# A change to a kernel

A Trainium2 kernel in raw Bass. Each change is traced through the code before it is run; then its result is given, and at the end why.

## The inputs

From the reference program:

~~~python
D_MODEL = 1024
BATCH = 1
SEQ = 512
DEPTH = 1
MLA_HEADS = 8
MLA_Q_LORA = 256
MLA_KV_LORA = 128
MLA_NOPE = 64
MLA_ROPE = 32
MLA_V = 64
MLA_QK = MLA_NOPE + MLA_ROPE
MLA_WIDTH = MLA_HEADS * MLA_V
ROPE_THETA = 10000.0
FOX_HEADS = 8
FOX_HEAD_DIM = 64
FOX_WIDTH = FOX_HEADS * FOX_HEAD_DIM
Q_BLOCK = 128
IN_SPLIT_SIZES = (MLA_Q_LORA, MLA_KV_LORA, MLA_ROPE, FOX_WIDTH, FOX_WIDTH, FOX_WIDTH, FOX_HEADS, D_MODEL, D_MODEL)
IN_COLS = MLA_Q_LORA + MLA_KV_LORA + MLA_ROPE + 3 * FOX_WIDTH + FOX_HEADS + 2 * D_MODEL
N_EXPERTS = 64
N_GROUPS = 8
TOPK_GROUPS = 4
TOP_K = 6
D_EXPERT = 256
D_SHARED = 256
ROUTED_SCALE = 2.5
EXPERT_BLOCK = 128
N_MOD = 6
NORM_EPS = 1e-6
NEG_INF = -1e30
HEAD_DIM = 64
H_NSA = 4
H_DIL = 6
H_SB = 6
DIL_PAIRS = ((128, 1), (512, 4), (2048, 16))
N_DIL_GROUPS = len(DIL_PAIRS)
H_PER_DIL = H_DIL // N_DIL_GROUPS
CMP_LEN = 32
CMP_STRIDE = 16
CMP_HIDDEN = 128
SEL_BLOCK = 64
SEL_TOPK = 16
WIN_NSA = 512
D_FF = 4 * D_MODEL
RMS_EPS = 1e-6
def setup_inputs(seed=0):
    out = dict(first_inputs(seed))
    for name, value in second_inputs(seed + 1).items():
        if name != "x":
            out[name + "_2"] = value
    return out
def setup_inputs(seed=0):
    import zlib
    import numpy as np
    out = dict(_drawn_inputs(seed))
    spreads = {}
    factors = {'g_mix_norm': 3.141,
     'g_q_lat': 8.0,
     'g_kv_lat': 6.682,
     'norm_mix_2': 4.624,
     'norm_mlp_2': 3.387,
     'qk_gain_nsa_2': 8.0,
     'qk_gain_dil_2': 8.0,
     'cmp_pe_2': 2.871}
    for name, (base, spread) in spreads.items():
        noise = np.random.default_rng([zlib.crc32(name.encode()), seed]).standard_normal(out[name].shape)
        drawn = base * np.exp(spread * noise) if base else spread * noise
        out[name] = jnp.asarray(drawn.astype(out[name].dtype))
    for name, factor in factors.items():
        out[name] = (out[name] * factor).astype(out[name].dtype)
    return out
~~~

## The kernel

This version passes the check below. Parts that the changes do not touch are left out, as marked.

~~~python
from contextlib import ExitStack, contextmanager
import concourse.bass as bass
from concourse import mybir
F32 = mybir.dt.float32
F32R = mybir.dt.float32r
BF16 = mybir.dt.bfloat16
I32 = mybir.dt.int32
U32 = mybir.dt.uint32
ACT = mybir.ActivationFunctionType
ALU = mybir.AluOpType
AX = mybir.AxisListType
P = 128
# ... lines 13 to 28 left out
BLOCKS = S * TOPK // P + E
ROUTED_SCALE = 2.5
H_NSA, H_DIL, H_SB = 4, 6, 6
N_CMP = (S - 32) // 16 + 1
W2 = 2956
C2_KV, C2_G, C2_B, C2_C = 256, 640, 652, 1804
D_CAT = 768
FF = 4 * D
class Chain:
    def __init__(self, eng, sem):
        self.eng, self.sem, self.base, self.n = eng, sem, 0, 0
    def __call__(self, ins):
        self.n += 1
        ins.then_inc(self.sem, 1)
        self.eng.wait_ge(self.sem, self.base + self.n)
class Ctx:
    def __init__(self, nc, ctx):
        self.nc, self.ctx, self.stage_sems = nc, ctx, []
    def sem(self, name):
        self.stage_sems.append(self.nc.alloc_semaphore(name))
        return self.stage_sems[-1]
    @contextmanager
    def stage(self):
        with ExitStack() as st:
            yield st
        self.nc.clear_and_free_semaphores(self.stage_sems)
        self.stage_sems = []
        self.nc.all_engine_barrier()
    def sb(self, name, shape, dt=F32, ctx=None):
        return (ctx or self.ctx).enter_context(self.nc.sbuf_tensor(name, shape, dt))
    def dram(self, name, shape, dt=F32):
        return self.nc.dram_tensor(name, shape, dt).ap()
def bcast_rows(row, n):
    return row.broadcast_to([P, n])
def split_product(nc, out, left, right, start, stop):
    for i, (a, b) in enumerate(((0, 0), (0, 1), (1, 0))):
        mm = nc.tensor.matmul(out, left[a], right[b], start=start and i == 0, stop=stop and i == 2)
    return mm
def low_part(nc, dst, x, high):
# ... lines 68 to 95 stand in the diff
    return [cols[:, a, k, c0:c1] for a in range(2)]
def setup_stage(g, io):
    nc = g.nc
    NS = 2 * D // 512
    with g.stage() as st:
        w = g.sb("modw", [P, NS, KD, 512], ctx=st)
        ccol = g.sb("ccol", [P, 2, KD], ctx=st)
        cond = g.sb("cond", [P, KD, P], ctx=st)
        maskf = g.sb("maskf", [P, 5, 512], ctx=st)
        s_c = g.sem("c_loaded")
        s_const = g.sem("const_loaded")
        s_w = [g.sem(f"modw_loaded{i}") for i in range(NS)]
        s_sig = g.sem("cond_sigmoid")
        s_cond = g.sem("cond_ready")
        s_ps = g.sem("mod_psum_ready")
        s_dve = g.sem("setup_dve_steps")
        wmod = io["w_mod"][0].rearrange("(k p) n -> p k n", p=P)
        block = st.enter_context(nc.Block())
        @block.sync
        def _(sp):
            sp.dma_start(ccol[:, 0, :], io["c"].rearrange("a (k p) -> p (a k)", p=P),
                         allow_slow_non_contiguous=True).then_inc(s_c, 16)
            for i in range(NS):
                sp.dma_start(w[:, i], wmod[:, :, i * 512:i * 512 + 512]).then_inc(s_w[i], 16)
        @block.gpsimd
        def _(pool):
            pool.dma_start(g.mod[:, 0:2 * D], bcast_rows(io["b_mod"][:, 0:2 * D], 2 * D)).then_inc(s_const, 16)
            pool.dma_start(g.ident[:], io["const_ident"]).then_inc(s_const, 16)
            pool.dma_start(g.tri[:], io["const_tri"]).then_inc(s_const, 16)
            pool.dma_start(maskf[:], io["const_mask"]).then_inc(s_const, 16)
            pool.dma_start(g.iota[:], io["const_iota"]).then_inc(s_const, 16)
            pool.dma_start(g.ropec[:], io["const_rope"]).then_inc(s_const, 16)
            pool.dma_start(g.x[:], io["x"][0].rearrange("(t p) d -> p t d", p=P)).then_inc(s_const, 16)
        @block.scalar
        def _(act):
            act.wait_ge(s_c, 16)
            nc.scalar.activation(ccol[:, 1, :], ccol[:, 0, :], ACT.Sigmoid).then_inc(s_sig, 1)
        @block.vector
        def _(dve):
# ... lines 135 to 155 left out
class ModRest:
    def __init__(self, g, io, name, first):
        self.g, self.io, self.name, self.slabs = g, io, name, range(first, first + 2 * D, 512)
    def reserve(self, st):
        self.w = self.g.sb(self.name, [P, 2, KD, 512], ctx=st)
        self.s_w = [self.g.sem(f"{self.name}_loaded{i}") for i in range(2)]
# ... lines 162 to 202 left out
def norm_stage(g, name, gain, hT, scale=None, shift=None, h_dram=None, out_x=None):
    nc = g.nc
    with g.stage() as st:
# ... lines 206 to 227 left out
        def _(act):
# ... lines 229 to 233 left out
            if not out_x:
                for b in range(2 * NT):
                    act.wait_ge(s_t, b + 1)
                    k, t = 4 * (b % 2), b // 2
                    nc.scalar.copy(hT[:, 0, k:k + 4, t * P:t * P + P],
                                   g.ps[:, b, :].rearrange("p (k q) -> p k q", k=4)).then_inc(s_hi, 1)
        @block.vector
        def _(dve):
# ... lines 242 to 256 left out
            if not out_x:
                for b in range(2 * NT):
                    dve.wait_ge(s_hi, b + 1)
                    k, t = 4 * (b % 2), b // 2
                    low_part(nc, hT[:, 1, k:k + 4, t * P:t * P + P], g.ps[:, b, :].rearrange("p (k q) -> p k q", k=4),
# ... lines 262 to 272 left out
def turn_stage(g, name, rows, width, cols, dram=None):
    nc = g.nc
    n = width // P
    with g.stage() as st:
# ... lines 277 to 297 left out
        def _(act):
            for k in range(0, n, 2):
                act.wait_ge(s_t, k + 1)
                nc.scalar.copy(cols[:, k, :], g.ps[:, k % 8, :]).then_inc(s_act, 1)
# ... lines 302 to 306 left out
def turn_parts_stage(g, name, rows, width, cols):
    nc = g.nc
    n = width // P
    with g.stage() as st:
# ... lines 311 to 320 left out
        def _(act):
            for k in range(n):
                act.wait_ge(s_t, k + 1)
                nc.scalar.copy(cols[:, 0, k, :], g.ps[:, k, :]).then_inc(s_hi, 1)
        @block.vector
        def _(dve):
            for k in range(n):
                dve.wait_ge(s_hi, k + 1)
                low_part(nc, cols[:, 1, k, :], g.ps[:, k, :], cols[:, 0, k, :])
def project1_stage(g, io, hT, t1):
# ... lines 331 to 334 left out
    with g.stage() as st:
# ... lines 336 to 353 left out
        def evacuate(copy, s, t):
            src = g.ps[:, (s % 2) * 4 + t, :]
            if s == 0:
                return copy(t1["lat"][:, t, :], src[:, 0:416])
            if s == 1:
                return nc.scalar.mul(qk[:, t, :], src, DH ** -0.5) if owner(s, t) == "act" else \
                    nc.vector.tensor_scalar(qk[:, t, :], src, DH ** -0.5, None, ALU.mult)
            if s == 2:
                return copy(qk[:, t, :], src)
            if s == 3:
                return copy(t1["v_fox"][:, t, :], src)
            c = (s - 4) * 512
            return nc.scalar.activation(t1["gates"][:, t, c:c + 512], src, ACT.Sigmoid)
        block = st.enter_context(nc.Block())
        @block.sync
        def _(sp):
            for s, (_, c, width) in enumerate(slabs):
                for half in range(2):
                    w.load(sp, w_in[:, 4 * half:4 * half + 4, c:c + width], 0, 2 * s + half, width)
                if s in (3, 4):
                    for eng_done in (done(s - 2, 1), done(s - 2, 3)):
                        sp.wait_ge(*eng_done)
                    dst = (t1["fq_dram"], t1["fk_dram"])[s - 3].rearrange("(t p) s -> p t s", p=P)
                    sp.dma_start(dst, qk[:]).then_inc(s_st, 16)
            sp.wait_ge(s_st, 32)
        @block.gpsimd
        def _(pool):
            pool.dma_start(small[:, :, 0:8], w_in[:, :, C_FL:C_FL + 8]).then_inc(s_small, 16)
            pool.dma_start(small[:, :, 8:40], w_in[:, :, C_KR:C_KR + 32]).then_inc(s_small, 16)
            pool.dma_start(small[:, :, 40:56], w_in[:, :, C_KR + 16:C_KR + 32]).then_inc(s_small, 16)
            pool.dma_start(small[:, :, 56:72], w_in[:, :, C_KR:C_KR + 16]).then_inc(s_small, 16)
            pool.dma_start(bf[:], io["b_forget"].rearrange("a h -> h a"), allow_slow_non_contiguous=True).then_inc(s_small, 16)
        @block.tensor
        def _(pe):
            for s, (kind, _, width) in enumerate(slabs):
                for half in range(2):
                    q = 2 * s + half
                    w.ready(pe, 0, q)
                    for t in range(NT):
                        if s >= 2 and half == 0:
# ... lines 394 to 399 stand in the diff
                                left, right = w.at(q, j, t * P, t * P + P), parts_of(hT, k)
                            mm = split_product(nc, g.ps[:, (s % 2) * 4 + t, 0:width], left, right, k == 0, k == KD - 1)
                        mm.then_inc(s_ps, 1)
            pe.wait_ge(s_smallp, 2)
            for j, (c, m) in enumerate([(0, 8), (8, 32), (40, 32)]):
                pe.wait_ge(*done(n - 2, j))
                for k in range(KD):
                    mm = split_product(nc, g.ps[0:m, j, :], parts_of(smallp, k, c, c + m), parts_of(hT, k), k == 0, k == KD - 1)
                mm.then_inc(s_ps, 1)
        @block.scalar
        def _(act):
            for half in range(2):
                w.high(act, 0, half, s_ps, 4, slabs[0][2])
            for s in range(n):
                for half in range(2):
                    if s + 1 < n:
                        w.high(act, 0, 2 * s + 2 + half, s_ps, 4, slabs[s + 1][2])
                for t in range(NT):
                    if owner(s, t) == "act":
                        act.wait_ge(s_ps, 8 * s + 4 + t + 1)
                        if s == 2 and t == 0:
                            act.wait_ge(s_st, 16)
                        evacuate(nc.scalar.copy, s, t).then_inc(s_act, 1)
        @block.vector
        def _(dve):
            for half in range(2):
                w.low(dve, 0, half, s_ps, 4, slabs[0][2])
            dve.wait_ge(s_small, 80)
            nc.vector.tensor_copy(smallp[:, 0], small[:]).then_inc(s_smallp, 1)
            dve.wait_ge(s_smallp, 1)
            low_part(nc, smallp[:, 1], small[:], smallp[:, 0]).then_inc(s_smallp, 1)
            for s in range(n):
                for half in range(2):
                    if s + 1 < n:
                        w.low(dve, 0, 2 * s + 2 + half, s_ps, 4, slabs[s + 1][2])
                for t in range(2, NT):
                    if owner(s, t) == "dve":
                        dve.wait_ge(s_ps, 8 * s + 4 + t + 1)
                        if s == 2 and t == 2:
# ... lines 439 to 444 left out
def latent_stage(g, io, t1):
    nc = g.nc
    lat, rope = t1["lat"], t1["rope"]
    with g.stage() as st:
# ... lines 449 to 504 left out
        def _(dve):
# ... lines 506 to 514 left out
            for row, turn in ((0, 0.25), (1, 0.0)):
# ... lines 516 to 523 left out
                last = nc.vector.tensor_scalar(ang[:, row, :], ang[:, row, :], 3.1415925, -3.1415925, ALU.min, ALU.max)
            last.then_inc(s_ang, 1)
# ... lines 526 to 552 left out
def up_stage(g, io, t1):
    nc = g.nc
    MLA_SCALE = 96 ** -0.5
    with g.stage() as st:
# ... lines 557 to 615 left out
        def _(act):
# ... lines 617 to 619 left out
            for m in range(4):
                act.wait_ge(s_ps, 9 + m)
                nc.scalar.copy(kn[:, m, :], g.ps[:, m, :]).then_inc(s_act, 1)
# ... lines 623 to 635 left out
def at_least(eng, sem, base, value):
    if not isinstance(base, int) or base + value > 0:
        eng.wait_ge(sem, base + value)
def turns(eng, heads, body):
    n = heads // 2
    body(0, 0, False)
    if n > 1:
        with eng.Fori(1, n) as i:
            body(i, 8 * i, False)
    body(n, 8 * n, True)
def lagging(base, u, lag, drain):
    if (isinstance(base, int) and base == 0 and u < lag) or (drain and u >= lag):
        return None
    return (u - lag) % 8, u < lag
def fetch_heads(g, eng, heads, q, kk, q_parts, k_parts, s_qk, s_s):
    def fetch(head, j):
        for dst, parts in ((q, q_parts), (kk, k_parts)):
            r = 0
            for src, n, row in parts:
                eng.dma_start(dst[r:r + n, j, :], src[bass.ds(row(head), n), :]).then_inc(s_qk[j], 16)
# ... lines 656 to 658 left out
    with eng.Fori(1, heads // 2) as i:
        for j in range(2):
            eng.wait_ge(s_s, 8 * i - 4 + 4 * j)
            fetch(2 * i + j, j)
def attention_stage(g, name, heads, q_parts, k_parts, v, out, mask, stats=None, beside=None):
# ... lines 664 to 666 left out
    with g.stage() as st:
# ... lines 668 to 727 left out
        def _(act):
            def body(i, base, drain):
                for u in range(8):
# ... lines 731 to 737 left out
                    if (at := lagging(base, u, LT, drain)) is not None:
# ... lines 739 to 741 left out
                        nc.scalar.copy(pt[:, a % 4, 0:a % 4 + 1, :],
                                       g.ps[:, 4 + a % 2, 0:(a % 4 + 1) * P].rearrange("p (b s) -> p b s", s=P)
                                       ).then_inc(s_pt, 1)
            turns(act, heads, body)
        @block.vector
        def _(dve):
            def body(i, base, drain):
                for u in range(8):
                    if not drain:
                        at_least(dve, s_s, base, u + 1)
                        nc.vector.tensor_reduce(stats[:, 0, bass.ds(8 * i + u, 1)], g.ps[:, u % 4, 0:(u % 4 + 1) * P],
                                                AX.X, ALU.max, negate=True).then_inc(s_m, 1)
                    if (at := lagging(base, u, LV, drain)) is not None:
                        a, head = at[0], 2 * i + at[0] // 4 - 2 * at[1]
                        at_least(dve, s_p, base, u - LV + 1)
                        nc.vector.reciprocal(rl[:, a:a + 1], stats[:, 1, bass.ds(8 * i + u - LV, 1)]).then_inc(s_rl, 1)
                        at_least(dve, s_rl, base, u - LV + 1)
                        at_least(dve, s_o, base, u - LV + 1)
                        nc.vector.tensor_scalar(out(a % 4, head), g.ps[:, 6 + a % 2, 0:DH], rl[:, a:a + 1], None,
                                                ALU.mult).then_inc(s_od, 1)
            turns(dve, heads, body)
def merge_stage(g, io, oT, gates, merged):
    nc = g.nc
    with g.stage() as st:
        w = SplitWeights(g, "wo", st)
        part = g.sb("merge_part", [P, 2, 2, 512], ctx=st)
        s_ps = g.sem("merge_ready")
        s_ev = g.sem("merge_evacuated")
        s_dve = g.sem("merge_dve_steps")
        block = st.enter_context(nc.Block())
        @block.sync
        def _(sp):
            for q in range(4):
                n, j = q // 2, q % 2
                src = io[("w_o_mla", "w_o_fox")[j]][0].rearrange("(k p) n -> p k n", p=P)
                w.load(sp, src[:, :, n * 512:n * 512 + 512], 0, q)
        @block.tensor
        def _(pe):
            for q in range(4):
                n, j = q // 2, q % 2
                w.ready(pe, 0, q)
                for t in range(NT):
# ... lines 784 to 789 stand in the diff
        @block.scalar
        def _(act):
            for q in range(4):
                w.high(act, 0, q, s_ps, NT)
        @block.vector
        def _(dve):
            link = Chain(dve, s_dve)
            for q in range(3):
                w.low(dve, 0, q, s_ps, NT)
            for n in range(2):
                for t in range(NT):
                    dve.wait_ge(s_ps, NT * (2 * n + 1) + t + 1)
                    for j in range(2):
                        col = j * D + n * 512
                        ins = nc.vector.tensor_tensor(part[:, t % 2, j, :], g.ps[:, 4 * j + t, :],
                                                      gates[:, t, col:col + 512], ALU.mult)
                        if j == 0:
                            link(ins)
                    link(ins)
                    nc.vector.tensor_tensor(merged[:, t, n * 512:n * 512 + 512], part[:, t % 2, 0, :],
                                            part[:, t % 2, 1, :], ALU.add).then_inc(s_ev, 1)
                if n == 0:
                    w.low(dve, 0, 3, s_ps, NT)
def add_product_stage(g, name, colsT, w_dram, kt, gate=None):
    nc = g.nc
    kh = kt // 2
    w_d = w_dram.rearrange("(k p) n -> p k n", p=P)
    with g.stage() as st:
        w = SplitWeights(g, name + "_w", st, kh)
        part = g.sb(name + "_part", [P, 4, 512], ctx=st)
        s_ps = g.sem(name + "_ready")
        s_dve = g.sem(name + "_dve_steps")
        block = st.enter_context(nc.Block())
        @block.sync
        def _(sp):
            for q in range(4):
                n, c = q // 2, q % 2
                w.load(sp, w_d[:, kh * c:kh * c + kh, n * 512:n * 512 + 512], 0, q)
        @block.tensor
        def _(pe):
            for q in range(4):
                n, c = q // 2, q % 2
                w.ready(pe, 0, q)
# ... lines 833 to 838 stand in the diff
        @block.scalar
        def _(act):
            for q in range(4):
                w.high(act, 0, q, s_ps, NT)
        @block.vector
        def _(dve):
            link = Chain(dve, s_dve)
            for q in range(4):
                w.low(dve, 0, q, s_ps, NT)
            for n in range(2):
                for t in range(NT):
                    xs = g.x[:, t, n * 512:n * 512 + 512]
                    dve.wait_ge(s_ps, NT * (2 * n + 1) + t + 1)
                    if gate is None:
                        nc.vector.tensor_tensor(xs, g.ps[:, 4 * n + t, :], xs, ALU.add)
                    else:
                        link(nc.vector.tensor_tensor(part[:, t, :], g.ps[:, 4 * n + t, :],
                                                     gate[:, n * 512:n * 512 + 512], ALU.mult))
                        nc.vector.tensor_tensor(xs, part[:, t, :], xs, ALU.add)
def dump(g, dst, src, nm):
    nc = g.nc
    with g.stage() as st:
        s_out = g.sem(nm)
        block = st.enter_context(nc.Block())
        @block.sync
        def _(sp):
            sp.dma_start(dst, src).then_inc(s_out, 16)
            sp.wait_ge(s_out, 16)
def block1_mixer(g, io, dbg):
    nc = g.nc
    with ExitStack() as a:
        fq, fk = g.dram("fq_T", [HW, S]), g.dram("fk_T", [HW, S])
        fqa, fka = g.dram("fq_extra", [H1, 2, S]), g.dram("fk_extra", [H1, 2, S])
        qn, kn, qp, kpe = (g.dram(n, [r, S]) for n, r in (("qn_T", HW), ("kn_T", HW), ("qp_T", H1 * ROPE), ("kpe_T", ROPE)))
        t1 = {"fq_dram": fq, "fk_dram": fk, "fqa_dram": fqa, "fka_dram": fka, "qn_dram": qn, "kn_dram": kn,
              "qp_dram": qp, "kpe_dram": kpe}
        gates = t1["gates"] = g.sb("gates", [P, NT, 2 * D], ctx=a)
        with ExitStack() as b:
            t1["v_fox"] = g.sb("v_fox", [P, NT, HW], ctx=b)
# ... lines 878 to 912 left out
def shared_stage(g, io, hT, gate_f):
    nc = g.nc
    with g.stage() as st:
# ... lines 916 to 955 left out
        def _(act):
            for i in range(3):
                act.wait_ge(s_w[i], 16)
                nc.scalar.copy(wp[:, i, 0, :], w[:, i, :]).then_inc(s_hi, 1)
# ... lines 960 to 963 left out
        def _(dve):
            link = Chain(dve, s_dve)
            for i in range(3):
                dve.wait_ge(s_hi, i + 1)
                low_part(nc, wp[:, i, 1, :], w[:, i, :], wp[:, i, 0, :]).then_inc(s_lo, 1)
            for m in range(2):
# ... lines 970 to 974 left out
                low_part(nc, hidp[:, 1, m, :], hid[:, m, :], hidp[:, 0, m, :]).then_inc(s_h, 1)
# ... lines 976 to 981 left out
def route_stage(g, io, hT, r):
    nc = g.nc
    with g.stage() as st:
# ... lines 985 to 1002 left out
        be = g.sb("block_expert", [P, E + 2], ctx=st)
# ... lines 1004 to 1071 left out
        def _(dve):
# ... lines 1073 to 1077 left out
            low_part(nc, wp[:, 1], w[:], wp[:, 0]).then_inc(s_wp, 1)
# ... lines 1079 to 1147 left out
def expert_stage(g, io, r):
# ... lines 1149 to 1151 left out
    KH = KD // 2
    with g.stage() as st:
        raw = g.sb("exp_raw", [P, 2, 3, 2048], ctx=st)
        parts = g.sb("exp_parts", [P, 4, 2, 2048], F32R, ctx=st)
# ... lines 1156 to 1163 left out
        s_raw = [[g.sem(f"expert_{n}_loaded{i}") for i in range(2)] for n in ("first_half", "second_half", "down")]
# ... lines 1165 to 1194 left out
        def steps(eng, body):
            for u in range(UNROLL):
                body(u, u, True, 0)
            with eng.Fori(1, STEPS // UNROLL) as i:
                for u in range(UNROLL):
                    body(UNROLL * i + u, u, False, i)
        def used_steps(eng, step, tail):
            used = used_blocks(eng)
            def body(b, u, first, i):
# ... lines 1204 to 1206 left out
                with eng.If(b + 1 < used):
                    step(b, u, False, i, True)
                with eng.If(b + 1 == used):
                    step(b, u, False, i, False)
                if tail:
                    with eng.If(b == used):
                        tail(b, u, False, i)
            steps(eng, body)
        def used_blocks(eng):
            return eng.value_load(r["n_col"][0:1, 0:1], min_val=24, max_val=BLOCKS)
        def rhs_of(piece, k):
            return [parts[:, piece, a, k * 512:k * 512 + 512] for a in range(2)]
        @block.sync
        def _(sp):
            used = used_blocks(sp)
            def gate_up(b, u, wait):
                e = sp.value_load(r["be_row"][0:1, bass.ds(b, 1)], min_val=0, max_val=E - 1)
                for half in range(2):
# ... lines 1225 to 1227 left out
                    for j, src in enumerate((wg_d, wu_d)):
                        sp.dma_start(raw[:, u % 2, half, 1024 * j:1024 * j + 1024],
                                     src[bass.ds(e, 1), :, 1024 * half:1024 * half + 1024].rearrange("a p n -> p (a n)")
                                     ).then_inc(s_raw[half][u % 2], 16)
            def down(b, u, wait):
# ... lines 1233 to 1236 left out
                sp.dma_start(raw[:, u % 2, C, :], wd_d[bass.ds(e, 1)].rearrange("a p n -> p (a n)")).then_inc(s_raw[C][u % 2], 16)
# ... lines 1238 to 1248 left out
        def _(pool):
# ... lines 1250 to 1289 left out
            for half in range(2):
                pool.wait_ge(s_raw[half][0], ((used + 2) >> 1) * 32)
                pool.wait_ge(s_raw[half][1], ((used + 1) >> 1) * 32)
# ... lines 1293 to 1340 left out
        def free_place(eng, kind, b, first, u):
            if kind == C:
                eng.wait_ge(s_piece, done(B, b, first, u))
            elif kind == B and not (first and u == 0):
                eng.wait_ge(s_piece, done(A, b - 1, first, u - 1))
            elif kind == A and not (first and u < 3):
                eng.wait_ge(s_piece, done(C, b - 3, first, u - 3))
        @block.scalar
        def _(act):
            def high(kind, b, u, first, i):
                act.wait_ge(s_raw[kind][u % 2], (64, 64, 32)[kind] * i + (32, 32, 16)[kind] * (u // 2 + 1))
                free_place(act, kind, b, first, u)
                dst = parts[:, place(kind, u), 0, :]
                src = raw[:, u % 2, kind, :]
                if kind != C:
                    dst = dst.rearrange("p (k j f) -> p j k f", k=KH, j=2)
                    src = src.rearrange("p (j k f) -> p j k f", j=2, k=KH)
                nc.scalar.copy(dst, src).then_inc(s_hi[kind], 1)
            def high_rows(b, u):
                act.wait_ge(s_xt, b + 1)
                nc.scalar.copy(xT[:, u % 2, 0], g.ps[:, 0:2, :].rearrange("p b (k q) -> p (b k) q", k=4)).then_inc(s_xh, 1)
            def copy_y(b, u, first, i, multiplied=None):
# ... lines 1363 to 1366 left out
                nc.scalar.copy(y[:, o, :], g.ps[:, 5:7, :].rearrange("p b n -> p (b n)")).then_inc(s_y, 1)
            def step(b, u, first, i, more):
# ... lines 1369 to 1386 left out
                nc.scalar.copy(hT[:, u % 2, 0], g.ps[:, 4, 0:2 * P].rearrange("p (k q) -> p k q", k=2)).then_inc(s_hh, 1)
            used_steps(act, step, lambda b, u, first, i: copy_y(b, u, first, i, 3 * b))
        @block.vector
        def _(dve):
            def low(kind, b, u, first):
                dve.wait_ge(s_hi[kind], b + 1)
                dst = parts[:, place(kind, u), 1, :]
                high = parts[:, place(kind, u), 0, :]
                src = raw[:, u % 2, kind, :]
                if kind != C:
                    dst = dst.rearrange("p (k j f) -> p j k f", k=KH, j=2)
                    high = high.rearrange("p (k j f) -> p j k f", k=KH, j=2)
                    src = src.rearrange("p (j k f) -> p j k f", j=2, k=KH)
                low_part(nc, dst, src, high).then_inc(s_lo[kind], 1)
            def low_rows(b, u):
                dve.wait_ge(s_xh, b + 1)
                low_part(nc, xT[:, u % 2, 1], g.ps[:, 0:2, :].rearrange("p b (k q) -> p (b k) q", k=4),
                         xT[:, u % 2, 0]).then_inc(s_xl, 1)
            def step(b, u, first, i, more):
# ... lines 1406 to 1424 left out
                low_part(nc, hT[:, u % 2, 1], g.ps[:, 4, 0:2 * P].rearrange("p (k q) -> p k q", k=2),
# ... lines 1426 to 1508 left out
V_SEL, V_WIN, V_GATES, V_DIL, V_SB, V_COLS = 0, 64, 128, 140, 524, 908
Q_NSA, K_SEL, K_WIN, Q_DIL, K_DIL, Q_SB, K_SB, KV_CMP = 0, 4, 5, 6, 12, 18, 24, 30
N_COLS = 32
SPLITS2 = [(0, 256, "qk", Q_NSA * DH), (256, 384, "qk", KV_CMP * DH), (384, 448, "qk", K_SEL * DH), (448, 512, "v", V_SEL),
           (512, 576, "qk", K_WIN * DH), (576, 640, "v", V_WIN), (640, 652, "v", V_GATES), (652, 1036, "qk", Q_DIL * DH),
           (1036, 1420, "qk", K_DIL * DH), (1420, 1804, "v", V_DIL), (1804, 2188, "scaled", Q_SB * DH),
           (2188, 2572, "qk", K_SB * DH), (2572, 2956, "v", V_SB)]
def project2_stage(g, io, hT, qk, vv):
    nc = g.nc
    w_in = io["w_in_2"][0].rearrange("(k p) n -> p k n", p=P)
    groups = [(c, min(512, W2 - c)) for c in range(0, W2, 512)]
    with g.stage() as st:
        w = SplitWeights(g, "win2", st)
        s_ps = g.sem("proj2_ready")
        s_act = g.sem("proj2_act_evacuated")
        s_dve = g.sem("proj2_dve_evacuated")
        block = st.enter_context(nc.Block())
        n = len(groups)
        def pieces(s, t):
            c, width = groups[s]
            bank = g.ps[:, (s % 2) * 4 + t, :]
            out = []
            for c0, c1, kind, d in SPLITS2:
                a, b = max(c, c0), min(c + width, c1)
                if a < b:
                    dst = (vv if kind == "v" else qk)[:, t, d + a - c0:d + b - c0]
                    out.append((dst, bank[:, a - c:b - c], kind == "scaled"))
            return out
        @block.sync
        def _(sp):
            for s, (c, width) in enumerate(groups):
                for half in range(2):
                    w.load(sp, w_in[:, 4 * half:4 * half + 4, c:c + width], 0, 2 * s + half, width)
        @block.tensor
        def _(pe):
            for s, (_, width) in enumerate(groups):
                for half in range(2):
                    q = 2 * s + half
                    w.ready(pe, 0, q)
                    for t in range(NT):
                        if s >= 2 and half == 0:
# ... lines 1550 to 1555 stand in the diff
        @block.scalar
        def _(act):
            for s in range(-1, n):
                for half in range(2):
                    if s + 1 < n:
                        w.high(act, 0, 2 * s + 2 + half, s_ps, 4, groups[s + 1][1])
                for t in range(2 if s >= 0 else 0):
                    act.wait_ge(s_ps, 8 * s + 4 + t + 1)
                    for dst, src, scaled in pieces(s, t):
                        ins = nc.scalar.mul(dst, src, DH ** -0.5) if scaled else nc.scalar.copy(dst, src)
                    ins.then_inc(s_act, 1)
        @block.vector
        def _(dve):
            for s in range(-1, n):
                for half in range(2):
                    if s + 1 < n:
                        w.low(dve, 0, 2 * s + 2 + half, s_ps, 4, groups[s + 1][1])
                for t in range(2, NT if s >= 0 else 2):
                    dve.wait_ge(s_ps, 8 * s + 4 + t + 1)
                    for dst, src, scaled in pieces(s, t):
                        ins = nc.vector.tensor_scalar(dst, src, DH ** -0.5, None, ALU.mult) if scaled else \
                            nc.vector.tensor_copy(dst, src)
                    ins.then_inc(s_dve, 1)
def heads2_stage(g, io, qk, gate_logits, gates):
    nc = g.nc
    NH = Q_SB
    groups = [(Q_NSA, 4, 0), (K_SEL, 1, 1), (K_WIN, 1, 2), (Q_DIL, 6, 3), (K_DIL, 6, 4)]
    with g.stage() as st:
        sq = g.sb("head_squares", [P, NT, NH * DH], ctx=st)
        gn = g.sb("head_gains", [P, 5, DH], ctx=st)
        ss = g.sb("head_stats", [P, 3, NT * NH], ctx=st)
        s_ld = g.sem("head_gains_loaded")
        s_sq = g.sem("head_squared")
        s_ms = g.sem("head_mean_squares")
        s_rt = g.sem("head_roots")
        s_dve = g.sem("heads_dve_steps")
        block = st.enter_context(nc.Block())
        @block.sync
        def _(sp):
# ... lines 1595 to 1625 left out
def attend2_stage(g, io, colsT, vv, gates, catT):
# ... lines 1627 to 1634 left out
    with g.stage() as st:
# ... lines 1636 to 1784 left out
        def _(pe):
# ... lines 1786 to 1806 left out
            def soft_values(u):
# ... lines 1808 to 1813 left out
                if u < DIL:
                    v, first, last = V_DIL + (2 * (u % 3) + half) * DH, u % 3 == 0, u % 3 == 2
                else:
                    v, first, last = (V_SEL, V_WIN)[u % 2], u % 2 == 0, False
                for b in range(n):
                    mm = nc.tensor.matmul(out, vv[:, lo + b, v:v + DH], pt[:, u % 4, b, :], start=first and b == 0,
                                          stop=last and b == n - 1)
# ... lines 1821 to 1906 left out
        def _(act):
# ... lines 1908 to 1918 left out
            def soft_copy(u):
# ... lines 1920 to 1923 left out
                nc.scalar.copy(pt[:, u % 4, 0:n, :], g.ps[:, 2, 0:n * P].rearrange("p (b s) -> p b s", s=P)).then_inc(s_c, 1)
            def out_high(pair):
                act.wait_ge(s_o, PAIR_LAST[pair] + 1)
                nc.scalar.copy(catT[:, 0, (2, 0, 1)[pair], :], g.ps[:, 3, :]).then_inc(s_oh, 1)
            def stick_copy(j, t):
# ... lines 1929 to 1931 left out
                nc.scalar.copy(z[:, j % 2, packed(t)], g.ps[:, 4, 0:(t + 1) * P]).then_inc(s_bz, 1)
# ... lines 1933 to 1941 left out
            def stick_high(pair):
                act.wait_ge(s_bo, NT * (2 * pair + 2))
                nc.scalar.copy(catT[:, 0, 3 + pair, :], g.ps[:, 6, :]).then_inc(s_bh, 1)
            def compressed(k):
# ... lines 1946 to 1954 left out
                if k in range(16, 20):
                    b = k - 16
                    act.wait_ge(s_ct, b + 1)
                    nc.scalar.copy(cpT[:, b, :], g.ps[0:N, 7, :]).then_inc(s_cc, 1)
# ... lines 1959 to 1985 left out
        def _(dve):
# ... lines 1987 to 2013 left out
            def out_low(pair):
                tile = (2, 0, 1)[pair]
                dve.wait_ge(s_oh, pair + 1)
                low_part(nc, catT[:, 1, tile, :], g.ps[:, 3, :], catT[:, 0, tile, :]).then_inc(s_ol, 1)
# ... lines 2018 to 2032 left out
            def stick_low(pair):
                dve.wait_ge(s_bh, pair + 1)
                low_part(nc, catT[:, 1, 3 + pair, :], g.ps[:, 6, :], catT[:, 0, 3 + pair, :]).then_inc(s_bb, 1)
            def compressed(k):
                if k == 2:
                    dve.wait_ge(s_kv, 96)
                    for c in range(2):
                        src = kv[:, c, :].rearrange("p (n b) -> p b n", b=16)
                        for a in range(2):
                            ins = v.tensor_tensor(un[:, c, 8 * a:8 * a + 8, :], src[:, 0:16:2, a:a + N],
# ... lines 2043 to 2104 left out
                        stick_sums(j, at - 8)
                    if at == 16 and j % 2:
                        stick_low(j // 2)
                compressed(k)
                for pair in range(3):
                    if k == PAIR_LAST[pair] + LV:
                        out_low(pair)
def mlp_up_stage(g, io, hT, u):
    nc = g.nc
    TURNS = FF // 1024
    w_up = io["w_up_2"][0].rearrange("(k p) n -> p k n", p=P)
    with g.stage() as st:
        w = SplitWeights(g, "w_up", st)
        s_ps = g.sem("mlp_up_ready")
        s_re = g.sem("relu_ready")
        s_sq = g.sem("square_ready")
        block = st.enter_context(nc.Block())
        def turns_of(eng, body):
            body(0, 0)
            with eng.Fori(1, TURNS) as i:
                body(i, 4 * i)
        def strip(i, c):
            return u[:, bass.ds(8 * i + c, 1), :].rearrange("p a s -> p (a s)")
        @block.sync
        def _(sp):
            def body(i, base):
                for q in range(4):
                    half = q % 2
                    w.load(sp, w_up[:, 4 * half:4 * half + 4, bass.ds(1024 * i + 512 * (q // 2), 512)], base, q)
            turns_of(sp, body)
        @block.tensor
        def _(pe):
            def body(i, base):
                for q in range(4):
                    half = q % 2
                    w.ready(pe, base, q)
                    for m in range(4):
                        c = 4 * (q // 2) + m
                        if half == 0:
# ... lines 2144 to 2149 stand in the diff
            turns_of(pe, body)
        @block.scalar
        def _(act):
            def relus(i, base, grp):
                for m in range(4):
                    c = 4 * grp + m
                    act.wait_ge(s_ps, 4 * base + 8 * grp + 4 + m + 1)
                    nc.scalar.activation(strip(i, c), g.ps[:, c % 8, :], ACT.Relu).then_inc(s_re, 1)
            def body(i, base):
                for grp in range(2):
                    w.high(act, base, 2 * grp, s_ps, 4)
                    w.high(act, base, 2 * grp + 1, s_ps, 4)
                    if grp or not isinstance(base, int):
                        relus(i, base, grp - 1)
            turns_of(act, body)
            relus(TURNS, 4 * TURNS, -1)
        @block.vector
        def _(dve):
            def squares(i, base, grp):
                for m in range(4):
                    c = 4 * grp + m
                    dve.wait_ge(s_re, 2 * base + c + 1)
                    nc.vector.tensor_tensor(strip(i, c), strip(i, c), strip(i, c), ALU.mult).then_inc(s_sq, 1)
            def body(i, base):
                for grp in range(2):
                    w.low(dve, base, 2 * grp, s_ps, 4)
                    w.low(dve, base, 2 * grp + 1, s_ps, 4)
                    if grp or not isinstance(base, int):
                        squares(i, base, grp - 1)
            turns_of(dve, body)
            squares(TURNS, 4 * TURNS, -1)
def mlp_down_stage(g, io, u, out):
    nc = g.nc
    TURNS = FF // P // 8
    w_down = io["w_down_2"][0].rearrange("(k p) n -> p k n", p=P)
    with g.stage() as st:
        w = SplitWeights(g, "w_down", st)
        up = g.sb("hidden2_parts", [P, 2, 2, 4, S], F32R, ctx=st)
        s_uh = g.sem("hidden2_high_ready")
        s_ul = g.sem("hidden2_low_ready")
        s_ps = g.sem("mlp_down_ready")
        s_x = g.sem("x_ready")
        s_out = g.sem("out_stored")
        out_d = out.rearrange("(t p) d -> p t d", p=P)
        block = st.enter_context(nc.Block())
        def turns_of(eng, body):
            body(0, 0, 0)
            with eng.Fori(1, TURNS - 1) as i:
                body(i, 4 * i, 1)
            body(TURNS - 1, 4 * (TURNS - 1), 2)
        @block.sync
        def _(sp):
            def body(i, base, place):
                for q in range(4):
                    n = q % 2
                    w.load(sp, w_down[:, bass.ds(8 * i + 4 * (q // 2), 4), n * 512:n * 512 + 512], base, q)
            turns_of(sp, body)
            for t in range(NT):
                sp.wait_ge(s_x, NT + t + 1)
                sp.dma_start(out_d[:, t, :], g.x[:, t, :]).then_inc(s_out, 16)
            sp.wait_ge(s_out, 16 * NT)
        @block.tensor
        def _(pe):
            def body(i, base, place):
                for q in range(4):
                    c, n = q // 2, q % 2
                    if n == 0:
                        pe.wait_ge(s_uh, 2 * i + c + 1)
                        pe.wait_ge(s_ul, 2 * i + c + 1)
                    w.ready(pe, base, q)
# ... lines 2220 to 2225 stand in the diff
            turns_of(pe, body)
        @block.scalar
        def _(act):
            def body(i, base, place):
                for c in range(2):
                    at_least(act, s_ps, 4 * base, 8 * c - 8)
                    nc.scalar.copy(up[:, c, 0], u[:, bass.ds(8 * i + 4 * c, 4), :]).then_inc(s_uh, 1)
                    w.high(act, base, 2 * c, s_ps, 4)
                    w.high(act, base, 2 * c + 1, s_ps, 4)
            turns_of(act, body)
        @block.vector
        def _(dve):
            def body(i, base, place):
                for c in range(2):
                    at_least(dve, s_ps, 4 * base, 8 * c - 8)
                    dve.wait_ge(s_uh, 2 * i + c + 1)
                    low_part(nc, up[:, c, 1], u[:, bass.ds(8 * i + 4 * c, 4), :], up[:, c, 0]).then_inc(s_ul, 1)
                    w.low(dve, base, 2 * c, s_ps, 4)
                    w.low(dve, base, 2 * c + 1, s_ps, 4)
            turns_of(dve, body)
            for n in range(2):
                for t in range(NT):
                    dve.wait_ge(s_ps, 16 * TURNS - 8 + 4 * n + t + 1)
                    xs = g.x[:, t, n * 512:n * 512 + 512]
                    nc.vector.tensor_tensor(xs, g.ps[:, 4 * n + t, :], xs, ALU.add).then_inc(s_x, 1)
def block2(g, io, dbg, out):
    colsT = g.dram("heads_T", [N_COLS * DH, S])
    with ExitStack() as a:
        gates = g.sb("nsa_gates", [P, NT, 12], ctx=a)
        vv = g.sb("values2", [P, NT, V_COLS], ctx=a)
        with ExitStack() as b:
            qk = g.sb("qk2", [P, NT, N_COLS * DH], ctx=b)
            with ExitStack() as c:
                hT = g.sb("h3T", [P, 2, KD, S], F32R, ctx=c)
                norm_stage(g, "mix2", io["norm_mix_2"], hT)
                project2_stage(g, io, hT, qk, vv)
            heads2_stage(g, io, qk, vv[:, :, V_GATES:V_GATES + 12], gates[:])
            cols = g.sb("cols2", [P, N_COLS // 2, S], ctx=b)
            turn_stage(g, "heads2", qk, N_COLS * DH, cols, dram=colsT)
# ... lines 2265 to 2308 left out
def constants():
# ... lines 2310 to 2327 left out
    return {"const_ident": np.eye(P, dtype=f), "const_tri": np.triu(np.ones((P, P), f), 1), "const_mask": mask,
            "const_rope": rope, "const_iota": iota, "const_alibi_q": alibi_q.reshape(20, S), "const_alibi_k": alibi_k,
            "const_alibi_c": alibi_c, "const_cmp_mask": cmp_mask.astype(f),
            "const_assignments": (np.arange(TOPK * S, dtype=np.int32).reshape(TOPK, NT, P).transpose(2, 1, 0)).copy(),
# ... lines 2332 to 2346 left out
~~~

## The check

Each version is built for the chip and then run in the instruction-level simulator with its race detector on. The run must end, and the outputs must be finite and agree with the reference within bounds. A version can fail by a data race, a semaphore race, a deadlock, NaN or inf, wrong values, a read of memory that it has not written, or a refusal by the build. The simulator fills memory that was never written with NaN and refuses most reads of bytes that still belong to an earlier tile.

## Change 1, to the kernel above

~~~diff
--- before.py
+++ after.py
@@ -68,28 +68,58 @@
     return nc.vector.tensor_tensor(dst, x, high.bitcast(F32), ALU.subtract)
 class SplitWeights:
     def __init__(self, g, name, ctx, kt=4):
-        self.nc = g.nc
+        self.nc, self.kt = g.nc, kt
         self.raw = g.sb(name + "_raw", [P, 2, kt, 512], ctx=ctx)
         self.parts = g.sb(name + "_parts", [P, 2, 2, kt, 512], F32R, ctx=ctx)
         self.s_raw = [g.sem(f"{name}_loaded{i}") for i in range(2)]
         self.s_high = g.sem(name + "_high_ready")
         self.s_low = g.sem(name + "_low_ready")
+        self.s_first = g.sem(name + "_first_tiles_loaded")
+        self.s_first_high = g.sem(name + "_first_tiles_high_ready")
+        self.s_first_low = g.sem(name + "_first_tiles_low_ready")
+    def is_first(self, base, u):
+        return isinstance(base, int) and base + u == 0
     def load(self, eng, src, base, u, width=512):
+        if self.is_first(base, u):
+            for k in range(self.kt):
+                eng.dma_start(self.raw[:, 0, k, 0:width], src[:, k, :]).then_inc(self.s_first, 16)
+            return
         at_least(eng, self.s_high, base, u - 1)
         at_least(eng, self.s_low, base, u - 1)
         eng.dma_start(self.raw[:, u % 2, :, 0:width], src).then_inc(self.s_raw[u % 2], 16)
     def high(self, act, base, u, s_used, per_slab, width=512):
-        act.wait_ge(self.s_raw[u % 2], 8 * base + 16 * (u // 2) + 16)
+        if self.is_first(base, u):
+            for k in range(self.kt):
+                act.wait_ge(self.s_first, 16 * k + 16)
+                self.nc.scalar.copy(self.parts[:, 0, 0, k, 0:width], self.raw[:, 0, k, 0:width]
+                                    ).then_inc(self.s_high if k == self.kt - 1 else self.s_first_high, 1)
+            return
+        act.wait_ge(self.s_raw[u % 2], 8 * base + 16 * (u // 2) + 16 * (u % 2))
         at_least(act, s_used, per_slab * base, per_slab * (u - 1))
         self.nc.scalar.copy(self.parts[:, u % 2, 0, :, 0:width], self.raw[:, u % 2, :, 0:width]).then_inc(self.s_high, 1)
     def low(self, dve, base, u, s_used, per_slab, width=512):
+        if self.is_first(base, u):
+            for k in range(self.kt):
+                if k == self.kt - 1:
+                    dve.wait_ge(self.s_high, 1)
+                else:
+                    dve.wait_ge(self.s_first_high, k + 1)
+                low_part(self.nc, self.parts[:, 0, 1, k, 0:width], self.raw[:, 0, k, 0:width], self.parts[:, 0, 0, k, 0:width]
+                         ).then_inc(self.s_low if k == self.kt - 1 else self.s_first_low, 1)
+            return
         dve.wait_ge(self.s_high, base + u + 1)
         at_least(dve, s_used, per_slab * base, per_slab * (u - 1))
         low_part(self.nc, self.parts[:, u % 2, 1, :, 0:width], self.raw[:, u % 2, :, 0:width],
                  self.parts[:, u % 2, 0, :, 0:width]).then_inc(self.s_low, 1)
     def ready(self, pe, base, u):
-        pe.wait_ge(self.s_high, base + u + 1)
-        pe.wait_ge(self.s_low, base + u + 1)
+        if not self.is_first(base, u):
+            pe.wait_ge(self.s_high, base + u + 1)
+            pe.wait_ge(self.s_low, base + u + 1)
+    def tile_ready(self, pe, base, u, k, first_use):
+        if self.is_first(base, u) and first_use:
+            last = k == self.kt - 1
+            pe.wait_ge(self.s_high if last else self.s_first_high, 1 if last else k + 1)
+            pe.wait_ge(self.s_low if last else self.s_first_low, 1 if last else k + 1)
     def at(self, u, k, c0, c1):
         return [self.parts[:, u % 2, a, k, c0:c1] for a in range(2)]
 def parts_of(cols, k, c0=0, c1=S):
@@ -394,6 +424,7 @@
                             pe.wait_ge(*done(s - 2, t))
                         for j in range(4):
                             k = 4 * half + j
+                            w.tile_ready(pe, 0, q, j, t == 0)
                             if kind == "rows":
                                 left, right = parts_of(hT, k, t * P, t * P + P), w.at(q, j, 0, width)
                             else:
@@ -784,6 +815,7 @@
                     if n:
                         pe.wait_ge(s_ev, t + 1)
                     for k in range(4):
+                        w.tile_ready(pe, 0, q, k, t == 0)
                         mm = split_product(nc, g.ps[:, 4 * j + t, :], parts_of(oT, 4 * j + k, t * P, t * P + P),
                                            w.at(q, k, 0, 512), k == 0, k == 3)
                     mm.then_inc(s_ps, 1)
@@ -833,6 +865,7 @@
                 for t in range(NT):
                     for j in range(kh):
                         k = kh * c + j
+                        w.tile_ready(pe, 0, q, j, t == 0)
                         mm = split_product(nc, g.ps[:, 4 * n + t, :], parts_of(colsT, k, t * P, t * P + P),
                                            w.at(q, j, 0, 512), k == 0, k == kt - 1)
                     mm.then_inc(s_ps, 1)
@@ -1550,6 +1583,7 @@
                             pe.wait_ge((s_act, s_dve)[t // 2], 2 * (s - 2) + t % 2 + 1)
                         for j in range(4):
                             k = 4 * half + j
+                            w.tile_ready(pe, 0, q, j, t == 0)
                             mm = split_product(nc, g.ps[:, (s % 2) * 4 + t, 0:width], parts_of(hT, k, t * P, t * P + P),
                                                w.at(q, j, 0, width), k == 0, k == KD - 1)
                         mm.then_inc(s_ps, 1)
@@ -2144,6 +2178,7 @@
                             at_least(pe, s_sq, 2 * base, c - 7)
                         for j in range(4):
                             k = 4 * half + j
+                            w.tile_ready(pe, base, q, j, m == 0)
                             mm = split_product(nc, g.ps[:, c, :], w.at(q, j, m * P, m * P + P), parts_of(hT, k),
                                                k == 0, k == KD - 1)
                         mm.then_inc(s_ps, 1)
@@ -2220,6 +2255,7 @@
                     for t in range(NT):
                         for k in range(4):
                             left = [up[:, c, a, k, t * P:t * P + P] for a in range(2)]
+                            w.tile_ready(pe, base, q, k, t == 0)
                             mm = split_product(nc, g.ps[:, 4 * n + t, :], left, w.at(q, k, 0, 512),
                                                place == 0 and c == 0 and k == 0, place == 2 and c == 1 and k == 3)
                         mm.then_inc(s_ps, 1)
~~~

### Trace

1. The diff, hunk by hunk.
   - `SplitWeights.__init__`: keeps `self.kt`; adds three semaphores per instance, `s_first`, `s_first_high`, `s_first_low`.
   - `is_first`: true only for a Python int base with `base + u == 0`, that is piece 0 of a stage.
   - `load`: piece 0 becomes `kt` DMAs into `raw[:, 0, k, 0:width]`, each adding 16 to `s_first`; other pieces are unchanged.
   - `high`: piece 0 becomes `kt` ScalarE copies; the `s_raw` target of other pieces becomes `8 * base + 16 * (u // 2) + 16 * (u % 2)`.
   - `low`: piece 0 becomes `kt` VectorE subtractions into `parts[:, 0, 1, k]`.
   - `ready`: no wait for piece 0. `tile_ready`: per-tile PE waits on first use.
   - Six PE loops (project1, merge, add_product, project2, mlp_up, mlp_down) call `tile_ready` before the products.

2. The changed `s_raw` target. Piece 0 no longer increments `s_raw[0]`. Pieces 2 and 4 bring it to 16 and 32; the formula gives 16*1+0 = 16 and 16*2+0 = 32. Pieces 1 and 3 bring `s_raw[1]` to 16 and 32; the formula gives 0+16 = 16 and 16+16 = 32. In the Fori stages with base 4: u=0 is the second increment of `s_raw[0]`, 32, formula 32+0 = 32; u=1 is the third of `s_raw[1]`, 48, formula 32+0+16 = 48; u=2 gives 48, the third of `s_raw[0]`; u=3 gives 64, the fourth of `s_raw[1]`. With base 12 and u=2, `s_raw[0]` holds 16*7 = 112, formula 96+16 = 112. All agree.

3. `s_high` and `s_low` counts. In piece 0 only k = kt-1 increments them, so each is 1 after the piece, as before. Piece 1 makes 2, and `base + u + 1` still matches.

4. Reuse of `raw[:, 0]`. `load` for u=2 waits `s_high >= 1` and `s_low >= 1`. The last of the four copies posts the first, the last of four subtractions the second. Are the reads of tiles 0 to 2 finished by then? The Trainium skill calls the ScalarE and VectorE queues strict FIFO. Moreover, the PE and DVE have per-tile waits, and the DVE subtraction k runs only after copy k is signalled. So ScalarE reads of tiles 0 to 2 are covered by `dve.wait_ge(self.s_first_high, k + 1)`; the VectorE reads rest on its in-order queue. No break found here.

5. PE waits. On q=0, t=0, k=0: `s_first_high >= 1`, `s_first_low >= 1`; k=1: 2, 2; k=2: 3, 3; k=3: `s_high >= 1`, `s_low >= 1`. Each of those increments comes from a single in-order engine, so value k+1 does mean tile k. For t=1 to 3 the PE has passed all the waits already. In project1 `first_use` is `t == 0`, in mlp_up `m == 0`, both the first visit. With `kt = kh` in add_product, `j` runs to kh-1 and last is kh-1. For kt=4, `s_first_high` ends at 3. No deadlock: sync issues without waits, ScalarE waits on `s_first`, VectorE on ScalarE, PE on both.

6. The DMA waits of piece 0. Sync issues, with kt=4 and no wait between:
   `eng.dma_start(self.raw[:, 0, k, 0:width], src[:, k, :]).then_inc(self.s_first, 16)` for k = 0, 1, 2, 3. ScalarE does `act.wait_ge(self.s_first, 16 * k + 16)`, so 16, 32, 48, 64.
   Question: does `s_first >= 16` mean tile 0 has landed? A destination has 128 partitions, so k=16 engines, each posting +1 to the semaphore when its own part lands. All four DMAs are in flight together. Engine 0 may finish its shares of tiles 0 and 1 and post 2, while engine 15 has posted nothing for tile 0. Example: 8 engines through both tiles post 16, and the other 8 engines' shares of tile 0 are absent. The DMA page of the Trainium skill states exactly this: two in-flight DMAs sharing a semaphore let a wait for 16·(k+1) pass before DMA k has landed, with stale partitions observed, and completion is not FIFO per issuing engine.
   So 16 can be met by a mix of increments of tiles 0 to 3. The same is true of 32 and 48. Only 64 is the full total and is sound.

7. Does anything else order these? Sync waits on nothing between the four DMAs; `at_least` is skipped by the `return` path. ScalarE has no other wait before its copy of tile 0. `s_first` is one semaphore, not a list. The suspicion is therefore not closed by any line.

8. Comparison with other shared semaphores visible. `s_small` takes five DMAs and is waited at 80, the total. `s_st` takes two stores; the wait at 16 in ScalarE precedes the second, since sync's second store waits on `done(2, ...)`, which follows it. `s_raw` is one per slot parity, with load u+2 held until `s_high` reaches u+1. Those waits name either a total or a single DMA in flight; the new ones at 16, 32 and 48 do neither.

9. Remaining places. Shapes: `src[:, k, :]` is `[128, width]`, equal to `raw[:, 0, k, 0:width]`; in mlp_up and mlp_down the first turn has i=0 so `bass.ds(0, ...)` is constant. The split copies on ScalarE and subtractions on VectorE read SBUF and write F32R SBUF, as the whole-piece forms do with the same dtypes. SBUF is not enlarged. Three more semaphores per stage are released by `clear_and_free_semaphores`, after all their increments have been met: `s_first` reaches 64 and is waited, `s_first_high` and `s_first_low` reach 3 and PE waits for 3.

10. Weighing. Counts, banks and lifetimes hold. The fault is the wait at 16 on `s_first` with up to 64 in increments outstanding: different DMAs' increments can meet it. It exists on every schedule as an unordered wait, in the first stage that uses `SplitWeights` (project1). The consequence, a ScalarE copy reading tile bytes still being written, is a data race too, but it follows from the ambiguous wait, so the semaphore race is the forecast, with the data race next.

Verdict before the run: it fails with a semaphore race (chance of passing: 6 in 100).

### Result

The version failed with a semaphore race.

~~~text
SemaphoreRace: Activation (I-1264) waits for semaphore $104 win_first_tiles_loaded >= 16, which can be met by SP (I-292) (incremented it to 16) and also by SP (I-295) (incremented it to 64): on hardware the wait may pass after either.
~~~

## Trying a fix

Step 6 found this fault: Activation (I-1264) waits for `win_first_tiles_loaded` >= 16 while SP's I-292 (to 16) and I-295 (to 64) are both unordered increments. The repair needs one semaphore per tile's DMA, each waited at its full 16, which keeps the four loads in flight.

~~~diff
--- before.py
+++ after.py
@@ -75,5 +75,5 @@
         self.s_high = g.sem(name + "_high_ready")
         self.s_low = g.sem(name + "_low_ready")
-        self.s_first = g.sem(name + "_first_tiles_loaded")
+        self.s_first = [g.sem(f"{name}_first_tile_loaded{k}") for k in range(kt)]
         self.s_first_high = g.sem(name + "_first_tiles_high_ready")
         self.s_first_low = g.sem(name + "_first_tiles_low_ready")
@@ -83,5 +83,5 @@
         if self.is_first(base, u):
             for k in range(self.kt):
-                eng.dma_start(self.raw[:, 0, k, 0:width], src[:, k, :]).then_inc(self.s_first, 16)
+                eng.dma_start(self.raw[:, 0, k, 0:width], src[:, k, :]).then_inc(self.s_first[k], 16)
             return
         at_least(eng, self.s_high, base, u - 1)
@@ -91,5 +91,5 @@
         if self.is_first(base, u):
             for k in range(self.kt):
-                act.wait_ge(self.s_first, 16 * k + 16)
+                act.wait_ge(self.s_first[k], 16)
                 self.nc.scalar.copy(self.parts[:, 0, 0, k, 0:width], self.raw[:, 0, k, 0:width]
                                     ).then_inc(self.s_high if k == self.kt - 1 else self.s_first_high, 1)
~~~

Each `s_first[k]` receives one DMA's 16 and is waited at 16, so no other increment can meet the wait. ScalarE passes all of them before it posts `s_high`, which still guards the reload of `raw[:, 0]`. The new cost is kt - 1 more semaphores per instance, three when kt is 4, freed with the stage and small beside the 256 on the core, of which some are reserved. The remaining risk is a later fault in the per-tile waits or the `s_raw` targets; both recount correctly. Chance of passing: 92 in 100.

The patched version passed the check.

The run confirms that the ambiguous wait is gone and that nothing it hid fails this check; the patched version was not run on a chip. The patch cures the fault: each wait counts one DMA's full 16, the loads of piece 0 stay unordered among themselves, and no overlap or part of the change is given up. It costs `kt` - 1 more semaphores per instance. The printed lines show no other place to mend.

## Why change 1 failed

The Trainium skill's DMA page decides the case: up to 16 SDMA engines finish independently, so only a full count that no other DMA in flight can add to says that the data has landed. Before the change piece 0 was one DMA on `s_raw[0]`, and `load` held piece 2, the next on it, until `s_high` had reached 1, after ScalarE's wait.

On hardware the copy could read stale weights: the skill reports stale partitions observed on trn2 when two DMAs in flight share a semaphore.

The trace in hindsight. The forecast of a semaphore race was right. Steps 6 and 7 decided it and hold: several DMAs are in flight on one semaphore with intermediate targets, and no other line orders them. Step 9's counts of 64 and 3 are for `kt` = 4; in general they are 16 times `kt` and `kt` - 1, and `add_product_stage` passes `kh`. The `s_raw` targets of step 2 recount correctly: 32, 48, 48 and 64 at base 4, and 112 at base 12 with u = 2. Step 10's placing in project1 rests on left-out lines that name the instance; the `win_` prefix in the message makes it likely. Step 8's use of `done` also rests on a left-out body. The patched version keeps the `s_raw` targets, the tile-wise `s_first_high` and `s_first_low` counts and the PE waits, so its pass bears out those targets, counts and waits, for the simulator only.

To carry over. When one DMA is split into several that are issued without waits between them, check that every wait on their semaphore is for the full total, or that each DMA in flight has its own semaphore.
